# A change to a kernel

A Trainium2 kernel in Tile. Each change is traced through the code before it is run; then its result is given, and at the end why.

## The inputs

From the reference program:

~~~python
D_MODEL = 1024
BATCH = 1
SEQ = 1024
DEPTH = 1
N_ATT_HEADS = 8
HEAD_DIM = 64
ATT_WIDTH = N_ATT_HEADS * HEAD_DIM
Q_BLOCK = 128
CONV_WIDTH = 512
CONV_K = 3
N_GROUPS = 4
EXPERTS_PER_GROUP = 4
N_EXPERTS = N_GROUPS * EXPERTS_PER_GROUP
TOP_K_IN_GROUP = 2
D_EXPERT = 256
PLE_DIM = 256
EPS = 1e-6
NEG_INF = -1e30
PROJ_SIZES = (ATT_WIDTH, ATT_WIDTH, ATT_WIDTH, N_ATT_HEADS,
              CONV_WIDTH, CONV_WIDTH, CONV_WIDTH, D_MODEL, D_MODEL)
PROJ_WIDTH = 3 * ATT_WIDTH + N_ATT_HEADS + 3 * CONV_WIDTH + 2 * D_MODEL
kernel_name = "hybrid_fox_shortconv_hmoe_block"
_drawn_inputs = setup_inputs
def setup_inputs(seed: int = 0) -> dict:
    key = jax.random.key(seed)
    ks = jax.random.split(key, 24)
    L, D = DEPTH, D_MODEL
    f32 = jnp.float32
    def nrm(k, shape, scale):
        return jax.random.normal(k, shape, f32) * scale
    def gain(k, shape):
        return 1.0 + 0.05 * jax.random.normal(k, shape, f32)
    return {
        "x": nrm(ks[0], (BATCH, SEQ, D), 1.0),
        "p": nrm(ks[1], (DEPTH, BATCH, SEQ, PLE_DIM), 1.0),
        "attn_norm_g": gain(ks[2], (L, D)),
        "w_in": nrm(ks[3], (L, D, PROJ_WIDTH), D ** -0.5),
        "b_f": 1.0 + 3.0 * jax.random.uniform(ks[4], (L, N_ATT_HEADS), f32),
        "q_norm_g": gain(ks[5], (L, HEAD_DIM)),
        "k_norm_g": gain(ks[6], (L, HEAD_DIM)),
        "conv_w": nrm(ks[7], (L, CONV_K, CONV_WIDTH), CONV_K ** -0.5),
        "w_out_att": nrm(ks[8], (L, ATT_WIDTH, D), ATT_WIDTH ** -0.5),
        "w_out_conv": nrm(ks[9], (L, CONV_WIDTH, D), CONV_WIDTH ** -0.5),
        "w_o": nrm(ks[10], (L, D, D), D ** -0.5),
        "ffn_norm_g": gain(ks[11], (L, D)),
        "w_rg": nrm(ks[12], (L, D, N_GROUPS), D ** -0.5),
        "b_rg": nrm(ks[13], (L, N_GROUPS), 0.01),
        "w_re": nrm(ks[14], (L, D, N_EXPERTS), D ** -0.5),
        "b_re": nrm(ks[15], (L, N_EXPERTS), 0.01),
        "w_gate": nrm(ks[16], (L, N_EXPERTS, D, D_EXPERT), D ** -0.5),
        "w_up": nrm(ks[17], (L, N_EXPERTS, D, D_EXPERT), D ** -0.5),
        "w_down": nrm(ks[18], (L, N_EXPERTS, D_EXPERT, D), D_EXPERT ** -0.5),
        "ple_norm_g": gain(ks[19], (L, D)),
        "w_pg": nrm(ks[20], (L, D, D), D ** -0.5),
        "w_ple": nrm(ks[21], (L, PLE_DIM, D), PLE_DIM ** -0.5),
    }
def setup_inputs(seed=0):
    import zlib
    import numpy as np
    out = dict(_drawn_inputs(seed))
    spreads = {}
    factors = {'q_norm_g': 4.421, 'k_norm_g': 4.69, 'b_rg': 7.815, 'b_re': 7.338, 'ple_norm_g': 6.962}
    for name, (base, spread) in spreads.items():
        noise = np.random.default_rng([zlib.crc32(name.encode()), seed]).standard_normal(out[name].shape)
        drawn = base * np.exp(spread * noise) if base else spread * noise
        out[name] = __import__('jax').numpy.asarray(drawn.astype(out[name].dtype))
    for name, factor in factors.items():
        out[name] = (out[name] * factor).astype(out[name].dtype)
    return out
~~~

## The kernel

This version passes the check below. Parts that the changes do not touch are left out, as marked.

~~~python
from contextlib import ExitStack
import concourse.bass as bass
import concourse.tile as tile
from concourse import mybir
from concourse.bass import ds
from concourse._compat import with_exitstack
F32 = mybir.dt.float32
F32R = mybir.dt.float32r
BF = mybir.dt.bfloat16
FP16 = mybir.dt.float16
I32 = mybir.dt.int32
AF = mybir.ActivationFunctionType
ALU = mybir.AluOpType
AX = mybir.AxisListType
PSUM = bass.MemoryType.PSUM
S = 1024
D = 1024
NT = 8
H = 8
DH = 64
PAIRS = 4
E = 16
C = 176
EPS = 1e-6
EARLY = [26, 27, 28, 29, 30, 31, 31, 31]
WARM = 60
LOOK = 300
GPOOL = [3, 4, 5, 6, 7]
XGB = 4
POB = 4
NEG = -1e30
@with_exitstack
def trunk_layer(ctx: ExitStack, tc: tile.TileContext, x, wq0, wq, wc, wgb, wga, wA, wB, wo, wr,
                we, wpg, wple, pT, vecs, gains, out, dbg=None):
    nc = tc.nc
    dbg = dbg or {}
    def dump(name, ap, dst=None):
        if name in dbg:
            nc.sync.dma_start(dbg[name] if dst is None else dst(dbg[name]), ap)
    def f(ap):
        return ap.bitcast(F32)
    def pool(stack, name, bufs=1, **kw):
        return stack.enter_context(tc.tile_pool(name=name, bufs=bufs, reuse_waits="tile", **kw))
    const = pool(ctx, "const")
    ps = pool(ctx, "ps", space=PSUM)
    yatt = tc.dram_tile([4, 128, S], F32, name="yatt")
    sga_d = tc.dram_tile([8, 128, S], F32, name="sga")
    cgb_d = tc.dram_tile([8, 128, S], F32, name="cgb")
    h2_d = tc.dram_tile([S, D], F32, name="h2d")
    mark_d = tc.dram_tile([1, 1], F32, name="mark")
    pl_d = tc.dram_tile([S, D], F32, name="pld")
    JB = C // 128
    Y_d = tc.dram_tile([E * C, D], F32, name="Yd")
    Yo_d = tc.dram_tile([(8 - JB) * E * 128, D], F32, name="Yod")
    brow = [tc.dram_tile([8, 256 * (s + 1)], F32, name=f"brow{s}") for s in range(4)]
    vt = const.tile([128, 48], F32, name="vt")
    nc.sync.dma_start(vt, vecs)
    gq = const.tile([128, 1], F32, name="gq")
    nc.vector.tensor_scalar(gq, vt[:, 0:1], DH ** -0.5, None, op0=ALU.mult)
    gk = vt[:, 1:2]
    identF = const.tile([128, 128], F32, name="identF")
    nc.gpsimd.memset(identF, 1.0)
    nc.gpsimd.affine_select(identF, identF, pattern=[[1, 128]], compare_op=ALU.is_equal, fill=0.0,
                            base=0, channel_multiplier=-1)
    identB = const.tile([128, 128], BF, name="identB")
# ... lines 66 to 68 left out
    maskB = const.tile([128, 128], BF, name="maskB")
# ... lines 70 to 72 left out
    mh = const.tile([128, 1], F32, name="mh")
    nc.vector.memset(mh, -0.5)
    def rsqrt(dst, src, n, parts, bias=EPS):
        nc.vector.tensor_scalar(dst, src, 1.0 / n, bias, op0=ALU.mult, op1=ALU.add)
        nc.gpsimd.tensor_tensor(dst, dst, mh.to_broadcast(parts), op=ALU.pow)
    def split(hi, lo, src, lo_eng=None):
        nc.scalar.activation(hi, src, AF.Copy)
        (lo_eng or nc.vector).tensor_tensor(lo, src, f(hi), op=ALU.subtract)
    def mm3(acc, whi, wlo, xhi, xlo, k, nk):
        nc.tensor.matmul(acc, lhsT=whi, rhs=xhi, start=k == 0, stop=False)
        nc.tensor.matmul(acc, lhsT=whi, rhs=xlo, start=False, stop=False)
        nc.tensor.matmul(acc, lhsT=wlo, rhs=xhi, start=False, stop=k == nk - 1)
    def bank(tag, bufs):
        return ps.tile([128, 512], F32, name=tag, tag=tag, bufs=bufs)
    def acc_bank():
        return bank("acc", 2)
    def tr_bank():
        return bank("tr", 2)
    def s_bank():
        return bank("s", 3)
    def o_bank():
        return bank("o", 1)
    def row_norm(work, xt, gb, ht, xg=None):
        junk = [s_bank(), s_bank()]
        ss = work.tile([128, 4], F32, name="rn_ss", bufs=2)
        for i in range(2):
            nc.scalar.activation(junk[i], xt[:, i * 512:(i + 1) * 512], AF.Square,
                                 accum_out=ss[:, i:i + 1])
        nc.vector.tensor_tensor(ss[:, 2:3], ss[:, 0:1], ss[:, 1:2], op=ALU.add)
        rsqrt(ss[:, 3:4], ss[:, 2:3], D, [128, 1])
        if gb is None:
            nc.scalar.activation(ht, xt if xg is None else xg, AF.Copy, scale=ss[:, 3:4])
        else:
            nc.vector.scalar_tensor_tensor(ht, xt, ss[:, 3:4], gb, op0=ALU.mult, op1=ALU.mult)
        return ss[:, 3:4]
    def transpose_split(src, hi, lo):
        for g in range(2):
            tr = tr_bank()
            for c in range(4):
                nc.tensor.transpose(tr[:, c * 128:(c + 1) * 128],
                                    src[:, (4 * g + c) * 128:(4 * g + c + 1) * 128], identF)
            t3 = tr.rearrange("p (c t) -> p c t", c=4)
            split(hi[:, 4 * g:4 * g + 4], lo[:, 4 * g:4 * g + 4], t3)
    hstack = ExitStack()
    hp = pool(hstack, "hT")
    hTh = hp.tile([128, 8, S], F32R, name="hTh")
    hTl = hp.tile([128, 8, S], F32R, name="hTl")
    astack = ExitStack()
    ap_ = pool(astack, "att", side="right")
    gA = ap_.tile([128, D], F32, name="base", bufs=3)
    ones8 = ap_.tile([8, 512], F32, name="ones8")
    nc.vector.memset(ones8, 1.0)
    cs = ap_.tile([8, S], F32, name="cs")
    def tokens_load(t):
        xt = ap_.tile([128, D], F32, name="P", bufs=5)
        nc.sync.dma_start(xt, x[t * 128:(t + 1) * 128, :])
        return xt
    def tokens_in(t, xt=None):
        if xt is None:
            xt = tokens_load(t)
        if t in GPOOL:
            nc.gpsimd.tensor_tensor(xg := ap_.tile([128, D], F32, name="base", bufs=3), xt, gA, op=ALU.mult)
            row_norm(ap_, xt, None, xg, xg)
            xt = xg
        else:
            row_norm(ap_, xt, gA, xt)
        dump("h", xt, lambda d: d[t * 128:(t + 1) * 128, :])
        transpose_split(xt, hTh[:, :, t * 128:(t + 1) * 128], hTl[:, :, t * 128:(t + 1) * 128])
    def wq_raw(p, k):
        raw = ap_.tile([128, 392], F32, name="wraw", bufs=3)
        if p == 0:
            nc.sync.dma_start(raw, wq0[:, k, :])
        else:
            nc.sync.dma_start(raw[:, :384], wq[p - 1, :, k, :])
        return raw
    def load_wq(p, raws=None):
        w = 392 if p == 0 else 384
        ws = []
        for k in range(8):
# ... lines 152 to 155 left out
            wh = ap_.tile([128, 392], F32R, name="wqh", bufs=9)
            wl = ap_.tile([128, 392], F32R, name="wql", bufs=9)
# ... lines 158 to 160 left out
    def project(p, t, w, ws, V, fz):
# ... lines 162 to 169 left out
        sq = ap_.tile([128, 256], F32, name="sq", bufs=2)
        nc.scalar.activation(sq, acc[:, :256], AF.Square)
        ss = ap_.tile([128, 8], F32, name="ss", bufs=2)
        nc.vector.tensor_reduce(ss[:, 0:4], sq.rearrange("p (h d) -> p h d", h=4), axis=AX.X, op=ALU.add)
        rsqrt(ss[:, 4:8], ss[:, 0:4], DH, [128, 4])
        qn = ap_.tile([128, 4, 2, DH], F32, name="qn", bufs=2)
        nc.vector.tensor_tensor(
            qn, acc[:, :256].rearrange("p (h d) -> p h d", h=4)[:, :, None, :].to_broadcast([128, 4, 2, DH]),
            ss[:, 4:8][:, :, None, None].to_broadcast([128, 4, 2, DH]), op=ALU.mult)
        vv = acc[:, 256:384].rearrange("p (h d) -> p h d", h=2)
        nc.scalar.activation(V[:, :, t, 0:DH], vv, AF.Copy)
        nc.vector.tensor_tensor(V[:, :, t, DH:], vv, f(V[:, :, t, 0:DH]), op=ALU.subtract)
        if p == 0:
            nc.scalar.activation(fz[:, t % 4, :], acc[:, 384:392], AF.Copy)
        return qn
    def finish(p, t, qn, Qh, Ql, K):
        i = t % 2
        tok = slice(t * 128, (t + 1) * 128)
        tr = tr_bank()
        for n in range(4):
            nc.tensor.transpose(tr[:, n * 128:(n + 1) * 128], qn[:, n].rearrange("p a d -> p (a d)"), identF)
        t4 = tr.rearrange("p (n t) -> p n t", n=4)
        q = slice(i * 128, (i + 1) * 128)
        nc.scalar.activation(Qh[:, :, q], t4[:, 0:2], AF.Copy, scale=gq)
        nc.vector.scalar_tensor_tensor(Ql[:, :, q], t4[:, 0:2], gq, f(Qh[:, :, q]),
                                       op0=ALU.mult, op1=ALU.subtract)
        nc.scalar.activation(K[:, :, tok], t4[:, 2:4], AF.Copy, scale=gk)
        nc.vector.scalar_tensor_tensor(K[64:128, :, tok], t4[64:128, 2:4], gk[64:128], f(K[64:128, :, tok]),
                                       op0=ALU.mult, op1=ALU.subtract)
    def forget(hf, fz):
        tmp = ap_.tile([128, 4, 512], F32, name="K", bufs=2)
        z, e, L, u = [tmp[:8, i] for i in range(4)]
        tr = tr_bank()
        for i in range(4):
            nc.tensor.transpose(tr[:8, i * 128:(i + 1) * 128], fz[:, i, :], identF)
        nc.vector.tensor_scalar(z, tr[:8], vt[:8, 34:35], None, op0=ALU.add)
        nc.vector.scalar_tensor_tensor(e, z, -1.0, z, op0=ALU.mult, op1=ALU.min)
        nc.scalar.activation(e, e, AF.Exp)
        nc.vector.tensor_scalar(u, e, 1.0, -1.0, op0=ALU.add, op1=ALU.add)
        nc.scalar.activation(L, e, AF.Ln, bias=1.0)
        nc.vector.tensor_tensor(e, e, u, op=ALU.subtract)
        nc.scalar.activation(u, L, AF.Exp, scale=-1.0)
        nc.vector.tensor_tensor(e, e, u, op=ALU.mult)
        nc.vector.tensor_tensor(L, L, e, op=ALU.add)
        nc.vector.scalar_tensor_tensor(L, z, 0.0, L, op0=ALU.min, op1=ALU.subtract)
        c0 = hf * 512
        nc.vector.tensor_tensor_scan(cs[:, c0:c0 + 512], ones8, L,
                                     0.0 if hf == 0 else cs[:, c0 - 1:c0], op0=ALU.mult, op1=ALU.add)
        rows = ap_.tile([128, 2, S], F32, name="V", bufs=2)
        for i, s in enumerate((2 * hf, 2 * hf + 1)):
            n = 256 * (s + 1)
            nc.gpsimd.tensor_scalar(rows[:8, i, :n], cs[:, :n], -1.0, cs[:, 256 * s:256 * s + 1],
                                    op0=ALU.mult, op1=ALU.add)
            nc.scalar.dma_start(brow[s], rows[:8, i, :n])
    def attend_s(p, s, hd, Qh, Ql, K):
        n = 256 * (s + 1)
        base = ap_.tile([128, S], F32, name="base", bufs=3)
        nc.sync.dma_start(base[:, :n], brow[s][2 * p + hd:2 * p + hd + 1, :].to_broadcast([128, n]))
        P = []
        for i in range(2):
            qt = 2 * s + i
            nk = (qt + 1) * 128
            pt = ap_.tile([128, S], F32, name="P", bufs=5)
            st = ap_.tile([128, 8], F32, name="st", bufs=4)
            q = slice(i * 128, (i + 1) * 128)
            nch = 0
            for c0 in range(0, n, 512):
                cw = min(512, n - c0)
                valid = min(cw, nk - c0)
                sb = s_bank()
                diag = c0 <= qt * 128 < c0 + cw
# ... lines 241 to 259 left out
    def attend_v(p, s, hd, P, V):
        ob = o_bank()
        for g in range(s + 1):
# ... lines 263 to 270 left out
            ph = ap_.tile([128, 2, 256], F32R, name="ph", bufs=3)
            pl = ap_.tile([128, 2, 256], F32R, name="pl", bufs=3)
# ... lines 273 to 284 left out
        yl = ap_.tile([128, 256], F32, name="yl", bufs=1)
        y = ap_.tile([64, 256], F32, name="yo", bufs=2)
# ... lines 287 to 293 left out
    LEAD = 7
    def block_in(m):
        p, t = blocks[m]
        if t == 0:
            W8[p] = load_wq(p, raw0 if p == 0 else None)
            st8["K", p] = ap_.tile([128, 2, S], F32R, name="K", bufs=2)
            st8["V", p] = ap_.tile([128, 2, 8, 128], F32R, name="V", bufs=2)
        if t % 2 == 0:
            s = t // 2
            st8["Q", p, s] = (ap_.tile([128, 2, 256], F32R, name="Qh", bufs=4),
                              ap_.tile([128, 2, 256], F32R, name="Ql", bufs=4))
            if p == 0 and s % 2 == 0:
                st8["f", s // 2] = ap_.tile([128, 4, 8], F32, name="fz", bufs=2)
        st8["qn", m] = project(p, t, *W8[p], st8["V", p], st8.get(("f", t // 4)))
    def block_out(m):
        p, t = blocks[m]
        finish(p, t, st8.pop(("qn", m)), *st8["Q", p, t // 2], st8["K", p])
        if p == 0 and t % 4 == 3:
            forget(t // 4, st8["f", t // 4])
    def scores(n):
        p, s, hd = units[n]
        st8["P", n] = attend_s(p, s, hd, *st8["Q", p, s], st8["K", p])
    def values(n):
        p, s, hd = units[n]
        attend_v(p, s, hd, st8.pop(("P", n)), st8["V", p])
    def early_gate(j):
        ws = []
        for k0 in range(0, 8, 3):
            kn = min(3, 8 - k0)
            raw = ap_.tile([128, 392], F32, name="wraw", bufs=3)
            nc.sync.dma_start(raw[:, :kn * 128], wga[j][:, k0 * 128:(k0 + kn) * 128])
            wh = ap_.tile([128, 392], F32R, name="wqh", bufs=9)
            wl = ap_.tile([128, 392], F32R, name="wql", bufs=9)
            split(wh[:, :kn * 128], wl[:, :kn * 128], raw[:, :kn * 128], nc.gpsimd)
            ws += [(wh[:, i * 128:(i + 1) * 128], wl[:, i * 128:(i + 1) * 128]) for i in range(kn)]
        sg = ap_.tile([128, S], F32, name="K", bufs=2)
# ... lines 330 to 370 left out
    yh = yp.tile([128, 4, S], F32R, name="yh")
    yl_ = yp.tile([128, 4, S], F32R, name="yl")
    cstack = ExitStack()
    cp = pool(cstack, "conv", side="right")
    def wpiece(pl_, src, kn, bufs, rawbufs):
        raw = pl_.tile([128, 1024], F32, name="wraw", bufs=rawbufs)
        nc.sync.dma_start(raw, src)
        wh = pl_.tile([128, 1024], F32R, name="wh", bufs=bufs)
        wl = pl_.tile([128, 1024], F32R, name="wl", bufs=bufs)
        split(wh, wl, raw)
        return (wh.rearrange("p (k m) -> p k m", k=kn), wl.rearrange("p (k m) -> p k m", k=kn))
    def feat_mm(wp, h):
        acc = acc_bank()
        for k in range(8):
            mm3(acc, wp[0][:, k], wp[1][:, k], hTh[:, k, h * 512:(h + 1) * 512],
                hTl[:, k, h * 512:(h + 1) * 512], k, 8)
        return acc
    wC = wpiece(cp, wc[0, 0], 8, 4, 3)
    bmh = cp.tile([128, 4, S], F32R, name="bmh")
    bml = cp.tile([128, 4, S], F32R, name="bml")
    sgs = [cp.tile([128, S], F32, name="sg", bufs=2)]
    for j in range(4):
# ... lines 393 to 396 left out
        Ct = cp.tile([128, S], F32, name="Ct", bufs=1)
        cu = cp.tile([128, S + 2], F32, name="cu", bufs=2)
        tt = cp.tile([128, S], F32, name="tt", bufs=2)
# ... lines 400 to 418 left out
    for j in range(8):
# ... lines 420 to 422 left out
        sg = sgs.pop() if sgs else cp.tile([128, S], F32, name="sg", bufs=2)
# ... lines 424 to 433 left out
    for p in range(4):
        yr = cp.tile([128, 1024], F32, name="wraw", bufs=3)
# ... lines 436 to 441 left out
    mTh = mp.tile([128, 8, S], F32R, name="mTh")
    mTl = mp.tile([128, 8, S], F32R, name="mTl")
# ... lines 444 to 446 left out
    late = [ep.tile([128, S], F32, name=n) for n in ("ga1", "gb1")]
    late += [ep.tile([128, S], F32R, name=n) for n in ("wh1", "wl1")]
    def gates_in(j):
        g = [late[i] if j == 1 else ep.tile([128, S], F32, name=f"g{'ab'[i]}{j % 2}") for i in range(2)]
        for t, d in zip(g, (sga_d, cgb_d)):
            nc.sync.dma_start(t, d[j])
        nc.scalar.activation(g[0], g[0], AF.Sigmoid)
        return g
    def wA_in(i):
        raw = ep.tile([128, 1024], F32, name="wraw")
        nc.sync.dma_start(raw, wA[i])
        wh, wl = late[2:] if i == 1 else [ep.tile([128, 1024], F32R, name=f"w{c}{i % 2}") for c in "hl"]
        split(wh, wl, raw)
        return [w.rearrange("p (k m) -> p k m", k=4) for w in (wh, wl)]
    with tc.high_priority(offset=LOOK):
        wAp = wA_in(0)
        gates = gates_in(0)
    for j in range(8):
# ... lines 465 to 468 left out
        for h in range(2):
# ... lines 470 to 474 left out
            nc.gpsimd.tensor_tensor(ga[:, hs], ga[:, hs], gb[:, hs], op=ALU.add)
            split(mTh[:, j, hs], mTl[:, j, hs], ga[:, hs])
    estack.close()
    ystack.close()
    xp = pool(ctx, "x2", side="right")
    x2 = xp.tile([128, NT, D], F32, name="x2")
    lg = xp.tile([128, NT, 20], F32, name="lg")
    for t in range(NT):
        nc.sync.dma_start(x2[:, t], x[t * 128:(t + 1) * 128, :])
    plep = pool(ctx, "ple", side="right")
    wpl = plep.tile([128, 2, D], F32, name="wpl")
    gp = pool(ctx, "route", side="right")
    rstack = ExitStack()
    rt = pool(rstack, "rt", side="right")
    pstack = ExitStack()
    plp0 = pool(pstack, "ple0", side="right")
    pTs = [pl_.tile([128, 2, 512], F32, name=f"pT{h}") for h, pl_ in enumerate((plp0, plep))]
    fstack = ExitStack()
    fp = pool(fstack, "fw", side="right")
    wrt = fp.tile([128, 8, 20], F32, name="wrt")
    nc.sync.dma_start(wrt, wr)
    nc.vector.tensor_tensor(wrt, wrt, vt[:, 40:48, None].to_broadcast([128, 8, 20]), op=ALU.mult)
    wos = []
    for k in range(8):
        raw = wp_.tile([128, D], F32, name="woraw", bufs=1)
        nc.sync.dma_start(raw, wo[:, k, :])
        wh = wp_.tile([128, D], F32R, name="woh", bufs=8)
        wl = wp_.tile([128, D], F32R, name="wol", bufs=8)
        split(wh, wl, raw)
        wos.append((wh, wl))
    def out_proj(t, h):
        tok = slice(t * 128, (t + 1) * 128)
        hs = slice(h * 512, (h + 1) * 512)
        a = acc_bank()
        for k in range(8):
            wh, wl = wos[k]
            nc.tensor.matmul(a, lhsT=mTh[:, k, tok], rhs=wh[:, hs], start=k == 0, stop=False)
            nc.tensor.matmul(a, lhsT=mTl[:, k, tok], rhs=wh[:, hs], start=False, stop=False)
            nc.tensor.matmul(a, lhsT=mTh[:, k, tok], rhs=wl[:, hs], start=False, stop=k == 7)
        nc.vector.tensor_tensor(x2[:, t, hs], a, x2[:, t, hs], op=ALU.add)
    def norm2(t):
        h2 = fp.tile([128, D], F32, name="h2", bufs=2)
        rs = row_norm(fp, x2[:, t], None, h2)
        nc.scalar.dma_start(h2_d[t * 128:(t + 1) * 128, :], h2)
        return rs
    def x2_t(t, g):
        xT = fp.tile([128, 4, 128], F32, name="x2T", bufs=2)
        tr = tr_bank()
        for c in range(4):
            nc.tensor.transpose(tr[:, c * 128:(c + 1) * 128], x2[:, t, (4 * g + c) * 128:(4 * g + c + 1) * 128], identF)
        if g:
            nc.vector.tensor_copy(xT.rearrange("p c t -> p (c t)"), tr)
        else:
            nc.scalar.activation(xT.rearrange("p c t -> p (c t)"), tr, AF.Copy)
        return xT
    def router_mm(t, xT, rs):
        rb = o_bank()
        for k in range(8):
            nc.tensor.matmul(rb[:, :20], lhsT=xT[k // 4][:, k % 4], rhs=wrt[:, k], start=k == 0, stop=k == 7)
        nc.vector.scalar_tensor_tensor(lg[:, t], rb[:, :20], rs, vt[:, 14:34], op0=ALU.mult, op1=ALU.add)
    def gt(name, shape, dt=F32):
        return gp.tile([128] + shape, dt, name=name)
    def bc(ap, shape):
        return ap.to_broadcast([128] + shape)
    V_ = nc.vector
    desc = gt("desc", [4])
# ... lines 541 to 558 left out
    slot = gt("slot", [2, NT])
    loc = gt("loc", [2, NT])
    loci = gt("loci", [2, NT], I32)
    NM = 16 * -(-C // 128)
    toki = gt("toki", [NM], I32)
    seen = gt("seen", [E], BF)
    CUT = 6
# ... lines 566 to 571 left out
    def slot_table(tb, new, n, a, b, last):
        w = b - a
        for c in range(2):
            for t in range(w):
                A = new([128], FP16)
                B = new([n], FP16)
                V_.tensor_scalar(A, lane, jlo[:, c, a + t:a + t + 1], None, op0=ALU.is_equal)
                V_.tensor_scalar(B, lane[:, :n], slot[:, c, a + t:a + t + 1], tokid[:, a + t:a + t + 1],
                                 op0=ALU.is_equal, op1=ALU.mult)
                nc.tensor.matmul(tb[:, :n], lhsT=A, rhs=B, start=c == 0 and t == 0 and a == 0,
                                 stop=last and c == 1 and t == w - 1)
    def place(ts, hi):
        V_.scalar_tensor_tensor(jlo[:, :, ts], hi, -128.0, rank[:, :, ts], op0=ALU.mult, op1=ALU.add)
        V_.scalar_tensor_tensor(slot[:, :, ts], hi, float(E), eid[:, :, ts], op0=ALU.mult, op1=ALU.add)
    def route(a, b, tb):
        n = b - a
        ts = slice(a, b)
        def tmp(name, shape, dt=F32):
            return rt.tile([128] + shape, dt, name=f"{name}{a}")
        x = lg[:, ts].rearrange("p t (s e) -> p (t s) e", e=4)
        G = tmp("G", [5 * n, 4, 4], BF)
        Q = tmp("Q", [5 * n, 4, 4], BF)
        xj, xi = bc(x[:, :, None, :], [5 * n, 4, 4]), bc(x[:, :, :, None], [5 * n, 4, 4])
        V_.tensor_tensor(Q, xj, xi, op=ALU.is_equal)
        V_.tensor_tensor(G, xj, xi, op=ALU.is_gt)
        V_.tensor_tensor(Q, Q, bc(low[:, None], [5 * n, 4, 4]), op=ALU.mult)
        V_.tensor_tensor(G, G, Q, op=ALU.add)
        cr = tmp("cr", [5 * n * 4])
        V_.tensor_reduce(cr, G.rearrange("p s i j -> p (s i) j"), axis=AX.X, op=ALU.add)
        R = tmp("R", [2, n, 5, 4], BF)
        V_.tensor_tensor(R.rearrange("p c t s e -> p c (t s e)"), bc(cr[:, None], [2, 20 * n]),
                         bc(both[:, :, None], [2, 20 * n]), op=ALU.is_equal)
        OH = tmp("OH", [2, n, 4, 4], BF)
# ... lines 605 to 633 left out
        slot_table(tb, lambda sh, dt: rt.tile([128] + sh, dt, name=f"oh{sh[0]}", bufs=4), NM,
# ... lines 635 to 664 left out
    for t in range(NT):
        out_proj(t, 0)
        if t:
            xT = [x2_t(t - 1, g) for g in range(2)]
        out_proj(t, 1)
        if t:
            router_mm(t - 1, xT, rs)
        rs = norm2(t)
        if t == 4:
            nc.sync.dma_start(wpl, wple)
            for h in range(2):
                nc.sync.dma_start(pTs[h], pT[:, :, h * 512:(h + 1) * 512])
        if t == CUT:
            gates1 = route(0, CUT, tb)
    with tc.high_priority():
        router_mm(NT - 1, [x2_t(NT - 1, g) for g in range(2)], rs)
        route2 = route(CUT, NT, tb)
        V_.tensor_copy(toki, tb[:, :NM])
    gates1()
    route2()
    dump("x2", x2, lambda d: d.rearrange("(t p) d -> p t d", p=128))
    dump("lg", lg)
    fstack.close()
    mstack.close()
    wq_ = pool(ctx, "wring")
    def wring(src):
        raw = wq_.tile([128, 1024], F32, name="wraw", bufs=2)
        nc.sync.dma_start(raw, src)
        wh = wq_.tile([128, 1024], F32R, name="wh", bufs=10)
        wl = wq_.tile([128, 1024], F32R, name="wl", bufs=10)
        split(wh, wl, raw)
        return wh, wl
    dump("toki", toki)
    dump("loci", loci)
# ... lines 699 to 703 left out
    cT = o_bank()
    nc.tensor.transpose(cT[:1, :128], cnt[:, 0:1], identF)
    cnt1 = gp.tile([1, 4], F32, name="cnt1")
    V_.tensor_reduce(cnt1[:, 0:1], cT[:1, :128], axis=AX.X, op=ALU.max)
    over = gp.tile([1, 1], I32, name="over")
    V_.tensor_scalar(over, cnt1[:, 0:1], float(C), None, op0=ALU.is_ge)
    def ple(t, po_pool):
        po = po_pool.tile([128, D], F32, name="po", bufs=POB if t < 4 else 2)
        for h in range(2):
            hs = slice(h * 512, (h + 1) * 512)
            a = acc_bank()
            for k in range(2):
                nc.tensor.matmul(a, lhsT=pTs[t // 4][:, k, (t % 4) * 128:(t % 4 + 1) * 128], rhs=wpl[:, k, hs],
                                 start=k == 0, stop=k == 1)
            if h or t < 4:
                nc.scalar.activation(po[:, hs], a, AF.Copy)
            else:
                V_.tensor_copy(po[:, hs], a)
        nc.scalar.dma_start(pl_d[t * 128:(t + 1) * 128, :], po)
    pop = pool(pstack, "po", side="right")
    for t in range(4):
        ple(t, pop)
    pstack.close()
    rstack.close()
    xstack = ExitStack()
    xq = pool(xstack, "moe", side="right")
    def wraw(src):
        raw = xq.tile([128, 1024], F32, name="wgu", bufs=5)
        nc.sync.dma_start(raw, src)
        return raw
    def expert_in(n, idx):
        tiles = [(0, 128)] if n <= 128 else [(0, 128), (128, n - 128)]
        xg = []
        for b, (o, r) in enumerate(tiles):
            xt = xq.tile([128, D], F32, name="xg", bufs=XGB)
            nc.gpsimd.indirect_dma_start(out=xt[:r], out_offset=None, in_=h2_d,
                                         in_offset=bass.IndirectOffsetOnAxis(ap=idx[b][:r], axis=0))
            xg.append(xt)
        return tiles, xg
    def expert_t(n, tiles, xg):
        xT = xq.tile([128, 8, C], F32, name="xT", bufs=2)
        for g in range(4):
            tr = tr_bank()
            t3 = tr.rearrange("p (c t) -> p c t", c=2)
            for c in range(2):
                d = 2 * g + c
                for b, (o, r) in enumerate(tiles):
                    nc.tensor.transpose(t3[:, c, o:o + r], xg[b][:r, d * 128:(d + 1) * 128], identF[:r, :r])
            if g % 2:
                for d in range(2 * g, 2 * g + 2):
                    nc.scalar.activation(xT[:, d, :n], t3[:, d % 2, :n], AF.Copy, scale=vt[:, 40 + d:41 + d])
            else:
                V_.tensor_tensor(xT[:, 2 * g:2 * g + 2, :n], t3[:, :, :n],
                                 bc(vt[:, 40 + 2 * g:42 + 2 * g, None], [2, n]), op=ALU.mult)
        return xT
    def expert_hid(n, xT, src, raws=None):
        hid = []
        for ft in range(2):
            ab = []
            for u in range(2):
                w = (raws.pop(0) if raws else wraw(src(2 * ft + u))).rearrange("p (k m) -> p k m", k=8)
                a = acc_bank() if u == 0 else bank("s", 3)
                for k in range(8):
                    nc.tensor.matmul(a[:, :n], lhsT=w[:, k], rhs=xT[:, k, :n], start=k == 0, stop=k == 7)
                ab.append(a)
            sg = xq.tile([128, C], F32, name="sg", bufs=2)
            nc.scalar.activation(sg[:, :n], ab[0][:, :n], AF.Sigmoid)
            V_.tensor_tensor(sg[:, :n], ab[0][:, :n], sg[:, :n], op=ALU.mult)
            V_.tensor_tensor(sg[:, :n], ab[1][:, :n], sg[:, :n], op=ALU.mult)
            hh = xq.tile([128, C], F32R, name="hh", bufs=4)
            hl = xq.tile([128, C], F32R, name="hl", bufs=4)
            split(hh[:, :n], hl[:, :n], sg[:, :n])
            hid.append((hh, hl))
        return hid
    def expert_out(tiles, hid, src, ydst, anchor=None):
        with ExitStack() as held:
            if anchor is not None:
                held.enter_context(tc.issue_after(anchor))
            wd = [wring(src(4)), wring(src(5))]
        for b, (o, r) in enumerate(tiles):
            yt = xq.tile([128, D], F32, name="yt", bufs=2)
            for h in range(2):
                hs = slice(h * 512, (h + 1) * 512)
                a = bank("s", 3)
                for k in range(2):
                    hh, hl = hid[k]
                    wh, wl = wd[k]
                    nc.tensor.matmul(a[:r], lhsT=hh[:, o:o + r], rhs=wh[:, hs], start=k == 0, stop=False)
                    nc.tensor.matmul(a[:r], lhsT=hl[:, o:o + r], rhs=wh[:, hs], start=False, stop=False)
                    nc.tensor.matmul(a[:r], lhsT=hh[:, o:o + r], rhs=wl[:, hs], start=False, stop=k == 1)
                if h:
                    nc.scalar.activation(yt[:r, hs], a[:r], AF.Copy)
                else:
                    V_.tensor_copy(yt[:r, hs], a[:r])
            nc.scalar.dma_start(ydst(b, r), yt[:r])
    def idx_of(e):
        return [toki[:, e:e + 1], toki[:, E + e:E + e + 1]]
    raws = [wraw(we[0, :, i * 1024:(i + 1) * 1024]) for i in range(4)]
    xin = {e: expert_in(C, idx_of(e)) for e in range(2)}
    mark = nc.sync.dma_start(mark_d, xin[0][1][1][0:1, 0:1])
    xTs = {0: expert_t(C, *xin[0])}
    wps = []
    for e in range(E):
        def src(i):
            return we[e, :, i * 1024:(i + 1) * 1024]
        if e >= E - 4:
            wps += [wring(wpg[:, k, :]) for k in range(2 * (e - E + 4), 2 * (e - E + 5))]
        if e + 2 < E:
            xin[e + 2] = expert_in(C, idx_of(e + 2))
        hid = expert_hid(C, xTs.pop(e), src, raws)
        if e + 1 < E:
            xTs[e + 1] = expert_t(C, *xin[e + 1])
        expert_out(xin.pop(e)[0], hid, src, lambda b, r: Y_d[e * C + b * 128:e * C + b * 128 + r, :],
                   mark.ins if e < 5 else None)
    ov = nc.values_load(over[0:1, 0:1], min_val=0, max_val=1,
                        skip_runtime_bounds_check_because="a comparison gives 0 or 1")
    with tc.If(ov > 0):
        tball = xq.tile([128, 128], I32, name="tball")
        thr = xq.tile([128, 7], F32, name="thr")
        nc.gpsimd.iota(thr, pattern=[[128, 7]], base=128, channel_multiplier=0, allow_small_or_imprecise_dtypes=True)
        cmp = xq.tile([128, 2 * NT, 7], F32, name="cmp")
        V_.tensor_tensor(cmp, bc(rank.rearrange("p c t -> p (c t)")[:, :, None], [2 * NT, 7]),
                         bc(thr[:, None, :], [2 * NT, 7]), op=ALU.is_ge)
        jhi = xq.tile([128, 2, NT], F32, name="jhi")
        V_.tensor_reduce(jhi.rearrange("p c t -> p (c t)"), cmp, axis=AX.X, op=ALU.add)
        place(slice(0, NT), jhi)
        tb2 = bank("s", 3)
        slot_table(tb2, lambda sh, dt: xq.tile([128] + sh, dt, name="xg", bufs=XGB), 128, 0, NT, True)
        V_.tensor_copy(tball, tb2[:, :128])
        with tc.For_i(JB * E, 8 * E, E) as jb:
            with tc.For_i(0, E) as ev:
                ix = xq.tile([128, 1], I32, name="ix")
                V_.tensor_copy(ix, tball[:, ds(jb + ev, 1)])
                def src(i):
                    return we[ds(ev, 1), :, i * 1024:(i + 1) * 1024].rearrange("a p m -> (a p) m")
                tl, xg = expert_in(128, [ix])
                hid = expert_hid(128, expert_t(128, tl, xg), src)
                expert_out(tl, hid, src, lambda b, r: Yo_d[ds((jb + ev - JB * E) * 128, 128), :])
        ro = xq.tile([128, 2, NT], F32, name="ro")
        go = xq.tile([128, 2, NT], F32, name="go")
        lo_ = xq.tile([128, 2, NT], I32, name="lo_")
        V_.scalar_tensor_tensor(go, rank, float(C), gate.rearrange("p t c -> p c t"), op0=ALU.is_ge, op1=ALU.mult)
        V_.tensor_scalar(ro, jhi, float(JB), float(-JB), op0=ALU.max, op1=ALU.add)
        V_.scalar_tensor_tensor(ro, ro, float(E), eid, op0=ALU.mult, op1=ALU.add)
        V_.scalar_tensor_tensor(ro, ro, 128.0, jlo, op0=ALU.mult, op1=ALU.add)
        V_.tensor_copy(lo_, ro)
        for t in range(NT):
            for c in range(2):
                yg = xq.tile([128, D], F32, name="xg", bufs=XGB)
                nc.gpsimd.indirect_dma_start(out=yg, out_offset=None, in_=Yo_d,
                                             in_offset=bass.IndirectOffsetOnAxis(ap=lo_[:, c, t:t + 1], axis=0))
                V_.scalar_tensor_tensor(x2[:, t], yg, go[:, c, t:t + 1], x2[:, t], op0=ALU.mult, op1=ALU.add)
    xstack.close()
    ip = pool(ctx, "fin", side="right")
    gP = ip.tile([128, D], F32, name="gP")
    nc.sync.dma_start(gP, gains[2:3, :].to_broadcast([128, D]))
    def mix(t):
        for c in range(2):
            yg = ip.tile([128, D], F32, name="yg", bufs=4)
            nc.gpsimd.indirect_dma_start(out=yg, out_offset=None, in_=Y_d,
                                         in_offset=bass.IndirectOffsetOnAxis(ap=loci[:, c, t:t + 1], axis=0))
            V_.scalar_tensor_tensor(x2[:, t], yg, gate_m[:, c, t:t + 1], x2[:, t], op0=ALU.mult, op1=ALU.add)
        h3 = ip.tile([128, D], F32, name="h3", bufs=2)
        row_norm(ip, x2[:, t], gP, h3)
        h3h = ip.tile([128, 8, 128], F32R, name="h3h", bufs=2)
        h3l = ip.tile([128, 8, 128], F32R, name="h3l", bufs=2)
        transpose_split(h3, h3h, h3l)
        return h3h, h3l
    def final(t, h3h, h3l):
        tok = slice(t * 128, (t + 1) * 128)
        plt = ip.tile([128, D], F32, name="plt", bufs=2)
        nc.sync.dma_start(plt, pl_d[tok, :])
        ot = ip.tile([128, D], F32, name="ot", bufs=2)
        for h in range(2):
            hs = slice(h * 512, (h + 1) * 512)
            a = acc_bank()
            for k in range(8):
                wh, wl = wps[k]
                nc.tensor.matmul(a, lhsT=h3h[:, k], rhs=wh[:, hs], start=k == 0, stop=False)
                nc.tensor.matmul(a, lhsT=h3l[:, k], rhs=wh[:, hs], start=False, stop=False)
                nc.tensor.matmul(a, lhsT=h3h[:, k], rhs=wl[:, hs], start=False, stop=k == 7)
            nc.scalar.activation(ot[:, hs], a, AF.Sigmoid)
            V_.tensor_tensor(ot[:, hs], ot[:, hs], plt[:, hs], op=ALU.mult)
            V_.tensor_tensor(ot[:, hs], ot[:, hs], x2[:, t, hs], op=ALU.add)
        nc.scalar.dma_start(out[0, tok, :], ot)
    with tc.high_priority():
        hs_ = mix(0)
    for t in range(4, NT):
        ple(t, ip)
    for t in range(NT):
        nx = mix(t + 1) if t + 1 < NT else None
        final(t, *hs_)
        hs_ = nx
def layouts(i):
# ... lines 898 to 900 left out
    def kmaj(w):
        return w.reshape(w.shape[0] // 128, 128, w.shape[1]).transpose(1, 0, 2)
    w_in = kmaj(a["w_in"][0])
    q, k, v, fl, B_, C_, u_, ga, gb = np.split(w_in, [512, 1024, 1536, 1544, 2056, 2568, 3080, 4104], axis=2)
    def pair(p):
        s = slice(p * 128, (p + 1) * 128)
        return [q[:, :, s], k[:, :, s], v[:, :, s]]
    def chunks(w, n):
        m = w.shape[2] // n
        return np.stack([w[:, :, j * m:(j + 1) * m].reshape(128, -1) for j in range(n)])
    o = {}
    o["x"] = a["x"][0]
    o["wq0"] = np.concatenate(pair(0) + [fl], axis=2)
    o["wq"] = np.stack([np.concatenate(pair(p), axis=2) for p in range(1, 4)])
    o["wc"] = np.stack([chunks(C_, 4), chunks(u_, 4), chunks(B_, 4)], axis=1)
    o["wgb"], o["wga"] = chunks(gb, 8), chunks(ga, 8)
    o["wA"], o["wB"] = chunks(kmaj(a["w_out_att"][0]), 4), chunks(kmaj(a["w_out_conv"][0]), 4)
    o["wo"] = kmaj(a["w_o"][0])
    o["wr"] = np.concatenate([kmaj(a["w_rg"][0]), kmaj(a["w_re"][0])], axis=2)
    ex = []
    for e in range(16):
        g, u = kmaj(a["w_gate"][0, e]), kmaj(a["w_up"][0, e])
        d = kmaj(a["w_down"][0, e])
        ex.append(np.concatenate([z[:, :, s].reshape(128, -1) for s in (slice(0, 128), slice(128, 256))
                                  for z in (g, u)] + [d[:, 0], d[:, 1]], axis=1))
    o["we"] = np.stack(ex)
    o["wpg"], o["wple"] = kmaj(a["w_pg"][0]), kmaj(a["w_ple"][0])
    o["pT"] = kmaj(a["p"][0, 0].T)
    vecs = np.zeros((128, 48), np.float32)
    vecs[:, 0] = np.tile(a["q_norm_g"][0], 2)
    vecs[:, 1] = np.tile(a["k_norm_g"][0], 2)
    for j in range(4):
        for t in range(3):
            vecs[:, 2 + 3 * j + t] = a["conv_w"][0, t, j * 128:(j + 1) * 128]
    vecs[:, 14:18] = a["b_rg"][0][None]
    vecs[:, 18:34] = a["b_re"][0][None]
    vecs[:8, 34] = a["b_f"][0]
    vecs[:, 40:48] = a["ffn_norm_g"][0].reshape(8, 128).T
    o["vecs"] = vecs
    o["gains"] = np.stack([a["attn_norm_g"][0], a["ffn_norm_g"][0], a["ple_norm_g"][0]])
    return {n: ac(z) for n, z in o.items()}
_ORDER = ["x", "wq0", "wq", "wc", "wgb", "wga", "wA", "wB", "wo", "wr", "we", "wpg", "wple", "pT", "vecs", "gains"]
def kernel(**inputs):
    import concourse.bacc as _bacc
    import concourse.tile as _tile
    from concourse import mybir as _mybir
    from concourse.bass_utils import run_bass_kernel_spmd as _run
    nc = _bacc.Bacc("TRN2", target_bir_lowering=False, num_devices=1)
    arrays, args = {}, []
    laid = layouts(inputs)
    for name in _ORDER:
        a = laid[name]
        arrays[f"in_{name}_dram"] = a
        args.append(nc.dram_tensor(f"in_{name}_dram", a.shape, _mybir.dt.from_np(a.dtype), kind="ExternalInput").ap())
    args.append(nc.dram_tensor("out_0_dram", (1, 1024, 1024), _mybir.dt.float32, kind="ExternalOutput").ap())
    with _tile.TileContext(nc) as tc:
        trunk_layer(tc, *args)
    r = _run(nc, [arrays], core_ids=[0])
    return r.results[0]["out_0_dram"]
~~~

## The check

Each version is built for the chip and then run in the instruction-level simulator with its race detector on. The run must end, and the outputs must be finite and agree with the reference within bounds. A version can fail by a data race, a semaphore race, a deadlock, NaN or inf, wrong values, a read of memory that it has not written, or a refusal by the build. The simulator fills memory that was never written with NaN and refuses most reads of bytes that still belong to an earlier tile. Tile gives a tile its slot at its first write; tiles of one tag take their slots in the order in which the code first writes them, while other ready work may be reordered; a deadlock over slots is found when the kernel is built.

## Change 1, to the kernel above

~~~diff
--- before.py
+++ after.py
@@ -23,8 +23,12 @@
 C = 176
 EPS = 1e-6
 EARLY = [26, 27, 28, 29, 30, 31, 31, 31]
-WARM = 60
+WARM = 30
 LOOK = 300
+HELD = 4
+RAWB = 4
+RING = 10
+PAD = 192
 GPOOL = [3, 4, 5, 6, 7]
 XGB = 4
 POB = 4
@@ -53,7 +57,7 @@
     Y_d = tc.dram_tile([E * C, D], F32, name="Yd")
     Yo_d = tc.dram_tile([(8 - JB) * E * 128, D], F32, name="Yod")
     brow = [tc.dram_tile([8, 256 * (s + 1)], F32, name=f"brow{s}") for s in range(4)]
-    vt = const.tile([128, 48], F32, name="vt")
+    vt = const.tile([128, 56], F32, name="vt")
     nc.sync.dma_start(vt, vecs)
     gq = const.tile([128, 1], F32, name="gq")
     nc.vector.tensor_scalar(gq, vt[:, 0:1], DH ** -0.5, None, op0=ALU.mult)
@@ -197,23 +201,23 @@
         nc.vector.scalar_tensor_tensor(K[64:128, :, tok], t4[64:128, 2:4], gk[64:128], f(K[64:128, :, tok]),
                                        op0=ALU.mult, op1=ALU.subtract)
     def forget(hf, fz):
-        tmp = ap_.tile([128, 4, 512], F32, name="K", bufs=2)
-        z, e, L, u = [tmp[:8, i] for i in range(4)]
+        tmp = ap_.tile([128, 5, 4, 8], F32, name="ft", bufs=1)
+        z, e, L, u, w = [tmp[:, i] for i in range(5)]
+        nc.vector.tensor_tensor(z, fz, vt[:, None, 48:56].to_broadcast([128, 4, 8]), op=ALU.add)
+        nc.vector.scalar_tensor_tensor(e, z, -1.0, z, op0=ALU.mult, op1=ALU.min)
+        nc.scalar.activation(e, e, AF.Exp)
+        nc.scalar.activation(L, e, AF.Ln, bias=1.0)
+        nc.vector.tensor_scalar(w, e, 1.0, None, op0=ALU.add)
+        nc.vector.scalar_tensor_tensor(u, w, -1.0, e, op0=ALU.add, op1=ALU.subtract)
+        nc.vector.reciprocal(w, w)
+        nc.vector.tensor_tensor(u, u, w, op=ALU.mult)
+        nc.vector.tensor_tensor(L, L, u, op=ALU.subtract)
+        nc.vector.scalar_tensor_tensor(L, z, 0.0, L, op0=ALU.min, op1=ALU.subtract)
         tr = tr_bank()
         for i in range(4):
-            nc.tensor.transpose(tr[:8, i * 128:(i + 1) * 128], fz[:, i, :], identF)
-        nc.vector.tensor_scalar(z, tr[:8], vt[:8, 34:35], None, op0=ALU.add)
-        nc.vector.scalar_tensor_tensor(e, z, -1.0, z, op0=ALU.mult, op1=ALU.min)
-        nc.scalar.activation(e, e, AF.Exp)
-        nc.vector.tensor_scalar(u, e, 1.0, -1.0, op0=ALU.add, op1=ALU.add)
-        nc.scalar.activation(L, e, AF.Ln, bias=1.0)
-        nc.vector.tensor_tensor(e, e, u, op=ALU.subtract)
-        nc.scalar.activation(u, L, AF.Exp, scale=-1.0)
-        nc.vector.tensor_tensor(e, e, u, op=ALU.mult)
-        nc.vector.tensor_tensor(L, L, e, op=ALU.add)
-        nc.vector.scalar_tensor_tensor(L, z, 0.0, L, op0=ALU.min, op1=ALU.subtract)
+            nc.tensor.transpose(tr[:8, i * 128:(i + 1) * 128], L[:, i], identF)
         c0 = hf * 512
-        nc.vector.tensor_tensor_scan(cs[:, c0:c0 + 512], ones8, L,
+        nc.vector.tensor_tensor_scan(cs[:, c0:c0 + 512], ones8, tr[:8],
                                      0.0 if hf == 0 else cs[:, c0 - 1:c0], op0=ALU.mult, op1=ALU.add)
         rows = ap_.tile([128, 2, S], F32, name="V", bufs=2)
         for i, s in enumerate((2 * hf, 2 * hf + 1)):
@@ -491,6 +495,8 @@
     pTs = [pl_.tile([128, 2, 512], F32, name=f"pT{h}") for h, pl_ in enumerate((plp0, plep))]
     fstack = ExitStack()
     fp = pool(fstack, "fw", side="right")
+    gF = fp.tile([128, D], F32, name="gF")
+    nc.sync.dma_start(gF, gains[1:2, :].to_broadcast([128, D]))
     wrt = fp.tile([128, 8, 20], F32, name="wrt")
     nc.sync.dma_start(wrt, wr)
     nc.vector.tensor_tensor(wrt, wrt, vt[:, 40:48, None].to_broadcast([128, 8, 20]), op=ALU.mult)
@@ -514,7 +520,7 @@
         nc.vector.tensor_tensor(x2[:, t, hs], a, x2[:, t, hs], op=ALU.add)
     def norm2(t):
         h2 = fp.tile([128, D], F32, name="h2", bufs=2)
-        rs = row_norm(fp, x2[:, t], None, h2)
+        rs = row_norm(fp, x2[:, t], gF, h2)
         nc.scalar.dma_start(h2_d[t * 128:(t + 1) * 128, :], h2)
         return rs
     def x2_t(t, g):
@@ -687,12 +693,12 @@
     fstack.close()
     mstack.close()
     wq_ = pool(ctx, "wring")
-    def wring(src):
-        raw = wq_.tile([128, 1024], F32, name="wraw", bufs=2)
+    def wring(src, lo_eng=None):
+        raw = wq_.tile([128, 1024], F32, name="wraw", bufs=RAWB)
         nc.sync.dma_start(raw, src)
-        wh = wq_.tile([128, 1024], F32R, name="wh", bufs=10)
-        wl = wq_.tile([128, 1024], F32R, name="wl", bufs=10)
-        split(wh, wl, raw)
+        wh = wq_.tile([128, 1024], F32R, name="wh", bufs=RING)
+        wl = wq_.tile([128, 1024], F32R, name="wl", bufs=RING)
+        split(wh, wl, raw, lo_eng)
         return wh, wl
     dump("toki", toki)
     dump("loci", loci)
@@ -708,7 +714,7 @@
     over = gp.tile([1, 1], I32, name="over")
     V_.tensor_scalar(over, cnt1[:, 0:1], float(C), None, op0=ALU.is_ge)
     def ple(t, po_pool):
-        po = po_pool.tile([128, D], F32, name="po", bufs=POB if t < 4 else 2)
+        po = po_pool.tile([128, D], F32, name="ot", bufs=POB if t < 4 else 3)
         for h in range(2):
             hs = slice(h * 512, (h + 1) * 512)
             a = acc_bank()
@@ -727,10 +733,6 @@
     rstack.close()
     xstack = ExitStack()
     xq = pool(xstack, "moe", side="right")
-    def wraw(src):
-        raw = xq.tile([128, 1024], F32, name="wgu", bufs=5)
-        nc.sync.dma_start(raw, src)
-        return raw
     def expert_in(n, idx):
         tiles = [(0, 128)] if n <= 128 else [(0, 128), (128, n - 128)]
         xg = []
@@ -741,7 +743,8 @@
             xg.append(xt)
         return tiles, xg
     def expert_t(n, tiles, xg):
-        xT = xq.tile([128, 8, C], F32, name="xT", bufs=2)
+        xT = xq.tile([128, 8, PAD + C], F32R, name="xT", bufs=2)
+        nc.gpsimd.memset(f(xT[:, :, n:PAD]), 0.0)
         for g in range(4):
             tr = tr_bank()
             t3 = tr.rearrange("p (c t) -> p c t", c=2)
@@ -749,23 +752,30 @@
                 d = 2 * g + c
                 for b, (o, r) in enumerate(tiles):
                     nc.tensor.transpose(t3[:, c, o:o + r], xg[b][:r, d * 128:(d + 1) * 128], identF[:r, :r])
-            if g % 2:
-                for d in range(2 * g, 2 * g + 2):
-                    nc.scalar.activation(xT[:, d, :n], t3[:, d % 2, :n], AF.Copy, scale=vt[:, 40 + d:41 + d])
-            else:
-                V_.tensor_tensor(xT[:, 2 * g:2 * g + 2, :n], t3[:, :, :n],
-                                 bc(vt[:, 40 + 2 * g:42 + 2 * g, None], [2, n]), op=ALU.mult)
+            split(xT[:, 2 * g:2 * g + 2, :n], xT[:, 2 * g:2 * g + 2, PAD:PAD + n], t3[:, :, :n])
         return xT
-    def expert_hid(n, xT, src, raws=None):
+    def gate_up(src):
+        return [wring(src(i)) for i in range(4)].__getitem__
+    def expert_hid(n, xT, ws):
         hid = []
         for ft in range(2):
             ab = []
             for u in range(2):
-                w = (raws.pop(0) if raws else wraw(src(2 * ft + u))).rearrange("p (k m) -> p k m", k=8)
+                wh, wl = [w.rearrange("p (k m) -> p k m", k=8) for w in ws(2 * ft + u)]
                 a = acc_bank() if u == 0 else bank("s", 3)
                 for k in range(8):
-                    nc.tensor.matmul(a[:, :n], lhsT=w[:, k], rhs=xT[:, k, :n], start=k == 0, stop=k == 7)
-                ab.append(a)
+                    def full():
+                        nc.tensor.matmul(a[:, :PAD + n], lhsT=wh[:, k], rhs=xT[:, k, :PAD + n], start=k == 0,
+                                         stop=k == 7)
+                    if k < 7:
+                        full()
+                    nc.tensor.matmul(a[:, :PAD], lhsT=wl[:, k], rhs=xT[:, k, :PAD], start=False, stop=False)
+                    if k == 7:
+                        full()
+                lo = xq.tile([128, C], F32, name="lo", bufs=4)
+                nc.scalar.activation(lo[:, :n], a[:, PAD:PAD + n], AF.Copy)
+                V_.tensor_tensor(lo[:, :n], a[:, :n], lo[:, :n], op=ALU.add)
+                ab.append(lo)
             sg = xq.tile([128, C], F32, name="sg", bufs=2)
             nc.scalar.activation(sg[:, :n], ab[0][:, :n], AF.Sigmoid)
             V_.tensor_tensor(sg[:, :n], ab[0][:, :n], sg[:, :n], op=ALU.mult)
@@ -775,11 +785,8 @@
             split(hh[:, :n], hl[:, :n], sg[:, :n])
             hid.append((hh, hl))
         return hid
-    def expert_out(tiles, hid, src, ydst, anchor=None):
-        with ExitStack() as held:
-            if anchor is not None:
-                held.enter_context(tc.issue_after(anchor))
-            wd = [wring(src(4)), wring(src(5))]
+    def expert_out(tiles, hid, src, ydst):
+        wd = [wring(src(4), nc.gpsimd), wring(src(5), nc.gpsimd)]
         for b, (o, r) in enumerate(tiles):
             yt = xq.tile([128, D], F32, name="yt", bufs=2)
             for h in range(2):
@@ -798,23 +805,25 @@
             nc.scalar.dma_start(ydst(b, r), yt[:r])
     def idx_of(e):
         return [toki[:, e:e + 1], toki[:, E + e:E + e + 1]]
-    raws = [wraw(we[0, :, i * 1024:(i + 1) * 1024]) for i in range(4)]
+    def we_src(e):
+        return lambda i: we[e, :, i * 1024:(i + 1) * 1024]
+    ws = gate_up(we_src(0))
     xin = {e: expert_in(C, idx_of(e)) for e in range(2)}
     mark = nc.sync.dma_start(mark_d, xin[0][1][1][0:1, 0:1])
     xTs = {0: expert_t(C, *xin[0])}
-    wps = []
     for e in range(E):
-        def src(i):
-            return we[e, :, i * 1024:(i + 1) * 1024]
-        if e >= E - 4:
-            wps += [wring(wpg[:, k, :]) for k in range(2 * (e - E + 4), 2 * (e - E + 5))]
-        if e + 2 < E:
-            xin[e + 2] = expert_in(C, idx_of(e + 2))
-        hid = expert_hid(C, xTs.pop(e), src, raws)
-        if e + 1 < E:
-            xTs[e + 1] = expert_t(C, *xin[e + 1])
-        expert_out(xin.pop(e)[0], hid, src, lambda b, r: Y_d[e * C + b * 128:e * C + b * 128 + r, :],
-                   mark.ins if e < 5 else None)
+        with ExitStack() as held:
+            if e < 3:
+                held.enter_context(tc.issue_after(mark.ins))
+            if e:
+                ws = gate_up(we_src(e))
+            if e + 2 < E:
+                xin[e + 2] = expert_in(C, idx_of(e + 2))
+            hid = expert_hid(C, xTs.pop(e), ws)
+            if e + 1 < E:
+                xTs[e + 1] = expert_t(C, *xin[e + 1])
+            expert_out(xin.pop(e)[0], hid, we_src(e), lambda b, r: Y_d[e * C + b * 128:e * C + b * 128 + r, :])
+    wps = [wring(wpg[:, k, :]) for k in range(HELD)]
     ov = nc.values_load(over[0:1, 0:1], min_val=0, max_val=1,
                         skip_runtime_bounds_check_because="a comparison gives 0 or 1")
     with tc.If(ov > 0):
@@ -837,7 +846,7 @@
                 def src(i):
                     return we[ds(ev, 1), :, i * 1024:(i + 1) * 1024].rearrange("a p m -> (a p) m")
                 tl, xg = expert_in(128, [ix])
-                hid = expert_hid(128, expert_t(128, tl, xg), src)
+                hid = expert_hid(128, expert_t(128, tl, xg), lambda i: wring(src(i)))
                 expert_out(tl, hid, src, lambda b, r: Yo_d[ds((jb + ev - JB * E) * 128, 128), :])
         ro = xq.tile([128, 2, NT], F32, name="ro")
         go = xq.tile([128, 2, NT], F32, name="go")
@@ -854,6 +863,7 @@
                                              in_offset=bass.IndirectOffsetOnAxis(ap=lo_[:, c, t:t + 1], axis=0))
                 V_.scalar_tensor_tensor(x2[:, t], yg, go[:, c, t:t + 1], x2[:, t], op0=ALU.mult, op1=ALU.add)
     xstack.close()
+    wps += [wring(wpg[:, k, :]) for k in range(HELD, 8)]
     ip = pool(ctx, "fin", side="right")
     gP = ip.tile([128, D], F32, name="gP")
     nc.sync.dma_start(gP, gains[2:3, :].to_broadcast([128, D]))
@@ -873,7 +883,7 @@
         tok = slice(t * 128, (t + 1) * 128)
         plt = ip.tile([128, D], F32, name="plt", bufs=2)
         nc.sync.dma_start(plt, pl_d[tok, :])
-        ot = ip.tile([128, D], F32, name="ot", bufs=2)
+        ot = ip.tile([128, D], F32, name="ot", bufs=3)
         for h in range(2):
             hs = slice(h * 512, (h + 1) * 512)
             a = acc_bank()
@@ -926,7 +936,7 @@
     o["we"] = np.stack(ex)
     o["wpg"], o["wple"] = kmaj(a["w_pg"][0]), kmaj(a["w_ple"][0])
     o["pT"] = kmaj(a["p"][0, 0].T)
-    vecs = np.zeros((128, 48), np.float32)
+    vecs = np.zeros((128, 56), np.float32)
     vecs[:, 0] = np.tile(a["q_norm_g"][0], 2)
     vecs[:, 1] = np.tile(a["k_norm_g"][0], 2)
     for j in range(4):
@@ -934,7 +944,7 @@
             vecs[:, 2 + 3 * j + t] = a["conv_w"][0, t, j * 128:(j + 1) * 128]
     vecs[:, 14:18] = a["b_rg"][0][None]
     vecs[:, 18:34] = a["b_re"][0][None]
-    vecs[:8, 34] = a["b_f"][0]
+    vecs[:, 48:56] = a["b_f"][0][None]
     vecs[:, 40:48] = a["ffn_norm_g"][0].reshape(8, 128).T
     o["vecs"] = vecs
     o["gains"] = np.stack([a["attn_norm_g"][0], a["ffn_norm_g"][0], a["ple_norm_g"][0]])
~~~

### Trace

1. The diff, in order.
- Constants: `WARM` 60 to 30; new `HELD`=4, `RAWB`=4, `RING`=10, `PAD`=192.
- `vt` 48 to 56 columns; in `layouts`, `b_f` moves from `vecs[:8, 34]` to `vecs[:, 48:56]`.
- `forget`: computes token-major in a new tag "ft", then transposes `L`; the scan reads PSUM; one "K" user is gone.
- `gF` in pool "fw"; `norm2` passes it.
- `wring`: "wraw" 2 to 4, optional `lo_eng`.
- `ple`: tag "po" becomes "ot"; in "fin" it shares the tag with `final`, bufs=3.
- `wraw`/"wgu" removed; gate/up weights go through `wring`.
- `expert_t`: `xT` is [128, 8, 368] F32R, with a memset of a gap, a split, and no gain.
- `expert_hid`: three-term products in two matmuls, new tag "lo".
- `issue_after` now wraps experts 0 to 2 whole; `wps` is loaded 4 before the `If` and 4 after it.

2. `forget` values. `fz` is [128,4,8] and `vt[:, None, 48:56]` broadcasts to that; the host writes `a["b_f"][0][None]` to all 128 rows. e = exp(-|z|). `w` = 1+e rounded, and `u` = (w-1)-e is its rounding error. `L` = Ln(w) - u/w, then min(z,0) - L, which is log-sigmoid. `reciprocal(w, w)` comes after `u` is formed from `w`, so no value is lost. Every plane of `tmp` is written before it is read.

3. `forget` layout. `L[:, i]` is [128,8] and its transpose is [8,128], placed at `tr[:8, i*128:...]`; four of them fill 512 columns. `block_out` calls it at t%4 == 3, after `project` wrote the four `fz` planes. The scan takes `ones8` from SBUF and `tr[:8]` from PSUM: one PSUM tensor input, which the Trainium skill's PSUM page allows for VectorE. Can the smaller number of "K" allocations cause a slot cycle? The removed tile was short-lived and its waits only delayed the remaining K tiles; the new "ft" tile waits only for the previous `forget`, which precedes it.

4. Gain. Formerly `h2_d` held the row without gain and `expert_t` multiplied by `vt[:, 40+d]`. Now `scalar_tensor_tensor(ht, xt, ss[:, 3:4], gb, ...)` applies `gains[1]`, which is `ffn_norm_g`, and `expert_t` has no multiplication. The router still reads raw `x2` with `wrt` scaled by `vt[:, 40:48]`, and `row_norm` still returns `ss[:, 3:4]`. The gain is applied exactly once on both paths, the overflow path too, since that also gathers `h2_d`.

5. `xT` coverage. For n=176 the memset covers 176:192, the split writes 0:176 and 192:368, and the matmuls read :368 and :192. For n=128 these are 128:192, 0:128, 192:320, read :320. No byte is read unwritten. The memset goes through `f(...)`, a float32 view of SBUF, legal for GpSimd; zero is exact in any rounding. Whether a builder check objects to a float32 producer of F32R bytes cannot be settled here; the Trainium skill does not say.

6. PSUM accumulation. k=0: the full matmul, start=True, writes columns 0:368; `wl` adds into 0:192. k=1..6: full, then `wl`. k=7: `wl` first, then full with stop=True over 0:368. The start matmul covers every column added to later, so `has_written` is right by the PSUM page's rule. 368 fp32 is 1472 bytes, within a 2048-byte bank. Columns 0:176 hold (wh+wl)·xhi, 192:368 hold wh·xlo; their sum lacks only wl·xlo, as `mm3` does.

7. Evacuation. ScalarE copies `a[:, PAD:PAD+n]` into `lo`; VectorE then adds `a[:, :n]` and `lo`. Do the two engines meet in one bank? The add reads `lo`, so the copy has ended first. "lo" has 4 slots; each half creates 2 and drops them after `sg`. `Sigmoid` and the products now read SBUF only. The next `s`/`acc` bank user waits for these readers.

8. Ring slots. Expert e takes four tiles, then two for `wd`: 6 of 10. For e=0 the first 4 DMAs use the 4 raw slots, freed by the splits. In e=1 the first four occupy slots 7 to 10, and its `wd` waits for e=0's gate/up tiles, whose last reader is `expert_hid(0)`; that needs only tiles already written. e=15 repeats this. After the loop 4 held tiles leave 6; an overflow trip reads gate/up tiles one at a time and then takes 2. After the `If`, 8 are held of 10. No wait points forward.

9. The anchor. `mark` reads `xin[0][1][1]`, the second gather for expert 0, which depends on `toki` and `h2_d`. Could it depend on a load queued behind it? Expert 0's four loads are traced before `mark`; later loads depend on it, never the reverse. The edges also reach only instructions on `mark`'s engine, so the gathers are not held.

10. GpSimd additions. Queue per expert: gathers for e+2, memset for `xT(e+1)`, two `wd` subtractions. Gathers e+2 need the "xg" tiles of e, read by `expert_t(e)` in the previous trip. The memset needs `xT(e-1)` released by `expert_hid(e-1)`. The subtraction `raw - f(wh)` needs the ScalarE copy and works on SBUF. In-order issue makes no cycle.

11. `wps` and "ot". `wps` has 8 entries by the time `final` reads them, k order 0..7. `ple(4..7)` write "ot" before `final(0)`, each freed by its store to `pl_d`; both declarations in "fin" say 3.

12. Space. MoE phase delta of the pools `wring` and "moe": wring +8192, xT +12288, "lo" +2816, "wgu" -20480: +2816 bytes. Visible totals: wring 98304, moe about 59264, x2 33408, ple 12288, const about 1312, route about 2000: near 206600 of about 208 KiB. The "fw" phase: mTh/mTl 65536, wo tiles 69632, fw 17088 with `gF`, x2 33408, ple 12288, `plp0` 4096, const and route about 3300, visible "rt" tiles about 5600: near 211000. That is within 2 KiB, and the tiles of the omitted lines are not countable. The attention pool gains 640 bytes on a similarly full phase, also with omitted tiles. Neither total can be closed; no printed line shows an overflow.

13. Weighing. Values, order, slots and PSUM state close on printed lines. The riskiest new access is the read of `xT[:, k, :PAD + n]`, closed by `nc.gpsimd.memset(f(xT[:, :, n:PAD]), 0.0)` with the split on both sides. What remains is a refusal by the build, for space in the "fw" phase or for the float32 memset of F32R bytes; neither is shown. The forecast is a pass, with H the main alternative.

Verdict before the run: it passes the check (chance of passing: 70 in 100).

### Result

The version passed the check.

## Why change 1 passed

A near version deadlocked:

~~~text
DeadlockException: Deadlock detected!
Tile wh_11260 (needed by I-11114, BassTileConditionalBlock from kernel.py::828) is waiting for a slot of tag 'wh' (without tag= or offset=, a tile's tag is its name) of pool 'wring' (bufs=10); only 8 of that tag's slots are held (by wh_11061, wh_11067, wh_11073, wh_11079, wh_11085, wh_11091, wh_11097, wh_11103), but this control-flow block can't start until as many are free as its body uses.
If the tiles on a line above must be live at the same time, raise bufs= for their tag or give some of them another tag.
  line 964, in kernel: with _tile.TileContext(nc) as tc:
~~~

From that version to this one:

~~~diff
--- before.py
+++ after.py
@@ -26,4 +26,5 @@
 WARM = 30
 LOOK = 300
+HELD = 4
 RAWB = 4
 RING = 10
@@ -755,5 +756,5 @@
         return xT
     def gate_up(src):
-        return [wring(src(i), nc.gpsimd if i < 0 else None) for i in range(4)]
+        return [wring(src(i)) for i in range(4)].__getitem__
     def expert_hid(n, xT, ws):
         hid = []
@@ -761,5 +762,5 @@
             ab = []
             for u in range(2):
-                wh, wl = [w.rearrange("p (k m) -> p k m", k=8) for w in ws[2 * ft + u]]
+                wh, wl = [w.rearrange("p (k m) -> p k m", k=8) for w in ws(2 * ft + u)]
                 a = acc_bank() if u == 0 else bank("s", 3)
                 for k in range(8):
@@ -823,5 +824,5 @@
                 xTs[e + 1] = expert_t(C, *xin[e + 1])
             expert_out(xin.pop(e)[0], hid, we_src(e), lambda b, r: Y_d[e * C + b * 128:e * C + b * 128 + r, :])
-    wps = [wring(wpg[:, k, :]) for k in range(8)]
+    wps = [wring(wpg[:, k, :]) for k in range(HELD)]
     ov = nc.values_load(over[0:1, 0:1], min_val=0, max_val=1,
                         skip_runtime_bounds_check_because="a comparison gives 0 or 1")
@@ -846,5 +847,5 @@
                     return we[ds(ev, 1), :, i * 1024:(i + 1) * 1024].rearrange("a p m -> (a p) m")
                 tl, xg = expert_in(128, [ix])
-                hid = expert_hid(128, expert_t(128, tl, xg), gate_up(src))
+                hid = expert_hid(128, expert_t(128, tl, xg), lambda i: wring(src(i)))
                 expert_out(tl, hid, src, lambda b, r: Yo_d[ds((jb + ev - JB * E) * 128, 128), :])
         ro = xq.tile([128, 2, NT], F32, name="ro")
@@ -863,4 +864,5 @@
                 V_.scalar_tensor_tensor(x2[:, t], yg, go[:, c, t:t + 1], x2[:, t], op0=ALU.mult, op1=ALU.add)
     xstack.close()
+    wps += [wring(wpg[:, k, :]) for k in range(HELD, 8)]
     ip = pool(ctx, "fin", side="right")
     gP = ip.tile([128, D], F32, name="gP")
~~~

The easiest place to break was the "wh"/"wl" ring around the overflow block. The near version's message names pool `wring` (bufs=10), 8 slots held, and states the rule: the control-flow block "can't start until as many are free as its body uses". The held eight are the `wps` tiles of `for k in range(8)`: eight names in even steps, and the only ring tiles made before the block that are read after it. They were loaded before `tc.If(ov > 0)` and are read only in `final`, after it. Two slots stay free, while one trip of the body creates six pairs: four gate/up and two `wd`. Nothing inside or before the block could release the eight, so the wait could not end.

In the passing version `wps = [wring(wpg[:, k, :]) for k in range(HELD)]` holds 4 and leaves 6. That covers the six pairs of a trip, even if each is counted. The other four come from `range(HELD, 8)` after `xstack.close()`, when the block's tiles are finished, so 8 of 10 are held in the tail. The lambda `lambda i: wring(src(i))` also loads the body's gate/up pieces as each is reached; whether the 4-held version would build with the eager list is not run.

The values hold too: the k=0 matmul with start covers columns 0 to 367 before any addition, and the memset fills the gap that it reads.

The trace in hindsight. The forecast was right. Step 8 decided it: 4 held tiles leave 6, a trip takes its gate/up tiles and then 2, and 8 of 10 are held after the `If`. It counted the right slots but did not state the entry rule, which comes only from the message: the whole block waits for its body's slots before starting. The sums recount: +2816 bytes in the MoE phase for the pools `wring` and "moe", 59264 for "moe", 17088 for "fw". The pass settles step 12's open totals, the fw phase and the attention pool, which rested on left-out tiles, and step 5's doubt about a float32 memset of F32R bytes: the build accepted both. A run on the chip is not run.

To carry over. When ring tiles are loaded before a Tile control-flow block and read after it, subtract them from bufs and check that the rest covers what the block's body uses, because the block needs those slots free before it starts.
